# A change to a kernel

A Trainium2 kernel in Tile. Each change is traced through the code before it is run; then its result is given, and at the end why.

## The inputs

From the reference program:

~~~python
D_MODEL = 1024
BATCH = 1
SEQ = 256
DEPTH = 1
PLE_DIM = 256
EPS = 1e-6
SSD_HEADS = 16
SSD_HEAD_DIM = 64
SSD_INNER = SSD_HEADS * SSD_HEAD_DIM
SSD_GROUPS = 2
SSD_STATE = 64
SSD_CONV = 4
SSD_CHUNK = 128
SSD_CONV_CH = SSD_INNER + 2 * SSD_GROUPS * SSD_STATE
ATT_HEADS = 16
ATT_HEAD_DIM = 64
ATT_INNER = ATT_HEADS * ATT_HEAD_DIM
MOBA_BLOCK = 256
MOBA_TOPK = 3
MOBA_QCHUNK = 16
ROPE_THETA = 10000.0
IN_SPLITS = (SSD_INNER, SSD_CONV_CH, SSD_HEADS, ATT_INNER, ATT_INNER, ATT_INNER, D_MODEL, D_MODEL)
IN_WIDTH = 7440
N_GROUPS = 4
EXPERTS_PER_GROUP = 8
TOPK_IN_GROUP = 2
D_EXPERT = 256
CHUNK = 64
HEAD_SIZE = 64
D_RWKV = D_MODEL
N_RWKV_HEADS = D_RWKV // HEAD_SIZE
D_CONV = D_MODEL
CONV_WIDTH = 31
D_DECAY_LORA = 64
D_AAA_LORA = 64
D_GATE_LORA = 128
D_FF = 4 * D_MODEL
N_BRANCHES = 2
RMS_EPS = 1e-6
LN_EPS = 1e-5
GN_EPS = 64e-5
DECAY_OFFSET = 0.5
COL_RKV = 3 * D_RWKV
COL_GLU = 2 * D_CONV
COL_GATE = N_BRANCHES * D_MODEL
_drawn_inputs = setup_inputs
def setup_inputs(seed=0):
    out = dict(first_inputs(seed))
    for name, value in second_inputs(seed + 1).items():
        if name != "x":
            out[name + "_2"] = value
    return out
def setup_inputs(seed=0):
    import zlib
    import numpy as np
    out = dict(_drawn_inputs(seed))
    spreads = {}
    factors = {'b_router_group': 8.0,
     'b_router_expert': 3.037,
     'ple_norm_w': 5.988,
     'b_gate_2': 3.402,
     'aaa_a0_2': 4.016,
     'k_k_2': 47.617,
     'k_a_2': 3.591,
     'ln_x_g_2': 4.08,
     'ln_x_b_2': 8.0,
     'conv_b_2': 4.31,
     'conv_ln_g_2': 3.192,
     'conv_ln_b_2': 8.0,
     'norm_ff_g_2': 3.181}
    for name, (base, spread) in spreads.items():
        noise = np.random.default_rng([zlib.crc32(name.encode()), seed]).standard_normal(out[name].shape)
        drawn = base * np.exp(spread * noise) if base else spread * noise
        out[name] = __import__('jax').numpy.asarray(drawn.astype(out[name].dtype))
    for name, factor in factors.items():
        out[name] = (out[name] * factor).astype(out[name].dtype)
    return out
~~~

## The kernel

This version passes the check below. Parts that the changes do not touch are left out, as marked.

~~~python
from contextlib import ExitStack
import numpy as np
import concourse.bass as bass
import concourse.tile as tile
from concourse import mybir
from concourse._compat import with_exitstack
F32 = mybir.dt.float32
F32R = mybir.dt.float32r
BF = mybir.dt.bfloat16
I32 = mybir.dt.int32
AF = mybir.ActivationFunctionType
ALU = mybir.AluOpType
AX = mybir.AxisListType
T = 256
D = 1024
NEG = -1.0e30
# ... lines 17 to 59 left out
        self.at = {}
        self.n = 0
    def add(self, name, width):
        self.at[name] = (self.n, width)
# ... lines 64 to 70 left out
def pack(i):
# ... lines 72 to 101 left out
    d["w_ff2"] = np.ascontiguousarray(i["w_ff2_2"][0].reshape(8, 2, 2, 128, 2, 512).transpose(0, 4, 1, 3, 2, 5))
    d["w_l1"] = _cut(np.concatenate([i["decay_w1_2"][0], i["aaa_a1_2"][0], i["gate_g1_2"][0]], axis=1), 256)[0]
    d["w_l2"] = np.ascontiguousarray(np.concatenate([i["decay_w2_2"][0], i["aaa_a2_2"][0]], axis=0))
# ... lines 105 to 111 stand in the diff
    coff2, d["const2"] = _lay([(n, c[n]) for n in _CONST2_ORDER])
    cw = i["conv_w"][0]
    pc = [("anw", _col(i["attn_norm_w"][0])), ("snw", _col(i["ssd_norm_w"][0])),
          ("convb", _col(i["conv_b"][0])),
          ("convw", np.concatenate([_col(cw[j]) for j in range(4)], axis=1)),
          ("dskip", _col(np.repeat(i["d_skip"][0], 64))),
          ("alog", _rep(i["a_log"][0])),
          ("dtb", np.concatenate([i["dt_bias"][0].reshape(16, 1), np.zeros((112, 1), np.float32)], axis=0)),
          ("rbias", np.concatenate([_rep(i["b_router_group"][0]), _rep(i["b_router_expert"][0])], axis=1)),
          ("mnw", _col(i["moe_norm_w"][0])), ("plw", _col(i["ple_norm_w"][0])), ("mixw", _col(i["norm_mix_g_2"][0])),
# ... lines 122 to 132 left out
class Net:
    def __init__(self, ctx, tc, a, off, tap=None):
# ... lines 135 to 137 left out
        self.cst = ec(tc.tile_pool(name="cst", bufs=1))
        self.tmp = ec(tc.tile_pool(name="tmp", bufs=2))
        self.ps = ec(tc.tile_pool(name="ps", bufs=4, space=bass.MemoryType.PSUM))
        self.uid = 0
        self.rr = 0
    def pool(self, name, bufs=1, side="left"):
        return self.tc.tile_pool(name=name, bufs=bufs, side=side, reuse_waits="tile")
    def streams(self, name, raw, wsp):
        st = ExitStack()
        self.raw, self.wsp = (st.enter_context(self.pool(name + n, b)) for n, b in (("raw", raw), ("wsp", wsp)))
        return st
    def work(self, name, na8=1, na4=2):
        st = ExitStack()
        self.act = self.sub = st.enter_context(self.pool(name))
        self.na8, self.na4 = na8, na4
        return st
# ... lines 154 to 156 left out
    def name(self, s):
        self.uid += 1
        return f"{s}_{self.uid}"
    def a8(self, dt=F32, shape=(128, 8, 256), s="a"):
        return self.act.tile(list(shape), dt, name=self.name(s), tag="a8", bufs=self.na8)
    def t2(self, shape=(128, 512), dt=F32, s="t", bufs=6):
        return self.tmp.tile(list(shape), dt, name=self.name(s), tag="t2", bufs=bufs)
    def small(self, shape, dt=F32, s="s", bufs=8):
        n = int(np.prod(shape[1:]))
        assert n <= 64
        return self.tmp.tile(list(shape), dt, name=self.name(s), tag="sm", bufs=14)
    def bank(self, shape=(128, 512), tag="A", s="ps", dt=F32):
        return self.ps.tile(list(shape), dt, name=self.name(s), tag=tag, bufs=4)
    def P(self, name, j=0, n=1):
        o, w = self.off["p"][name]
        return self.par[:, o + j:o + j + n]
    def C(self, name):
        for key, t in (("c0", "const0"), ("c", "const"), ("c2", "const2")):
            if name in self.off[key]:
                o, w = self.off[key][name]
                return getattr(self, t)[:, o:o + w]
    def fetch(self, src, shape=(128, 2, 512)):
        r = self.raw.tile(list(shape), F32, name=self.name("raw"), tag="raw")
# ... lines 180 to 183 left out
        hi = self.wsp.tile(list(r.shape), F32R, name=self.name("whi"), tag="whi")
        lo = self.wsp.tile(list(r.shape), F32R, name=self.name("wlo"), tag="wlo")
# ... lines 186 to 188 left out
    def pieces(self, src, n=512):
        for p in range(4):
            yield (2 * p, 2) + self.split(self.fetch(src[p], (128, 2, n)))
    def pin(self, on=True):
# ... lines 193 to 197 left out
    def feat(self, xh, xl, src, n=4, tag="A", pieces=None, pin=lambda i: None):
        nc = self.nc
        out = [self.bank((128, 256), tag) for _ in range(n)]
        for k0, kn, hi, lo in (self.pieces(src, 128 * n) if pieces is None else pieces):
            for f in range(n):
                c = slice(f * 128, f * 128 + 128)
                for k in range(kn):
                    kt = k0 + k
# ... lines 206 to 209 left out
    def toks(self, xh, xl, src, tag="A", pin=lambda i: None):
        out = [self.bank((128, 512), tag) for _ in range(2)]
        for k0, kn, hi, lo in self.pieces(src):
            self.tok_piece(out, xh, xl, k0, k0, kn, hi, lo, 7, pin)
        return out
    def tok_piece(self, out, xh, xl, x0, k0, kn, hi, lo, last, pin=lambda i: None):
        nc = self.nc
        for tt in range(2):
            s = slice(tt * 128, tt * 128 + 128)
            for k in range(kn):
                kt = k0 + k
# ... lines 221 to 224 left out
        V = self.nc.vector
        V.tensor_scalar(r.bitcast(I32), v.bitcast(I32), -0.5, 1597463007.0, op0=ALU.mult, op1=ALU.add)
        for _ in range(3):
# ... lines 228 to 240 left out
        self.rsqrt(ss, r, self.small(tuple(ss.shape), s="sd"))
# ... lines 242 to 249 left out
        nc.vector.tensor_reduce(s2, ss, axis=AX.X, op=ALU.add)
# ... lines 251 to 253 left out
        V = nc.vector
# ... lines 255 to 257 left out
        V.tensor_scalar(k, f, float(np.log2(np.e)), MAGIC, op0=ALU.mult, op1=ALU.add)
        V.tensor_scalar(k, k, MAGIC, None, op0=ALU.subtract)
# ... lines 260 to 266 left out
        V.tensor_scalar(p, f, c[8], None, op0=ALU.mult)
# ... lines 268 to 270 left out
        V.tensor_scalar(e, k, 127.0, 8388608.0, op0=ALU.add, op1=ALU.mult)
        V.scalar_tensor_tensor(out, p, 1.0, e.bitcast(F32), op0=ALU.add, op1=ALU.mult)
    def diag(self, r, n=2):
        out = []
        for tt in range(n):
# ... lines 276 to 279 left out
    def transpose_chunk(self, X, c, xh, xl, wcol=None, dg=None):
# ... lines 281 to 301 left out
    def load_consts(self):
        nc, a = self.nc, self.a
        self.X = self.cst.tile([128, 2, 1024], F32, name="X", tag="xp")
        for tt in range(2):
            nc.sync.dma_start(self.X[:, tt, :], a["x"][:, tt, :])
        for n, pool in (("const0", self.cst), ("par", self.cst), ("const", self.c1)):
# ... lines 308 to 310 left out
        self.ident = self.C("ident")
    def rope_tables(self):
        nc = self.nc
        pos = self.act.tile([128, 256], I32, name="pos", tag="pos")
        nc.sync.dma_start(pos, self.a["pos"])
        self.identb = self.c1.tile([128, 128], BF, name="identb")
# ... lines 317 to 322 stand in the diff
        nc.vector.tensor_scalar(ang, posf, self.C("invf"), None, op0=ALU.mult)
        k = self.t2((128, 256), s="k")
        MAGIC = 12582912.0
        nc.vector.tensor_scalar(k, ang, float(1.0 / (2.0 * np.pi)), MAGIC, op0=ALU.mult, op1=ALU.add)
        nc.vector.tensor_scalar(k, k, MAGIC, None, op0=ALU.subtract)
        tp = 2.0 * np.pi
        c1 = float(np.float32(np.round(tp * 256) / 256))
        c2 = float(np.float32(np.round((tp - c1) * 2.0 ** 20) / 2.0 ** 20))
        c3 = float(np.float32(tp - c1 - c2))
        for c in (c1, c2, c3):
# ... lines 333 to 335 left out
        self.sinT = self.act.tile([128, 256], F32, name="sinT", tag="sinT")
        self.cosT = self.act.tile([128, 256], F32, name="cosT", tag="cosT")
# ... lines 338 to 347 left out
        nc.scalar.activation(t, ps, AF.Identity, scale=self.P("convw", 30 + ft), bias=self.P("convb", ft))
# ... lines 349 to 353 left out
    def softplus(self, out, x, shape):
        nc = self.nc
        V = nc.vector
# ... lines 357 to 359 left out
        V.tensor_tensor(t, t, x, op=ALU.min)
        self.exp_small(u, t, shape)
        V.tensor_scalar(t, u, 2.0, None, op0=ALU.add)
# ... lines 363 to 366 left out
        acc = self.small(shape, s="spa")
# ... lines 368 to 371 left out
        V.scalar_tensor_tensor(acc, s, 2.0, acc, op0=ALU.mult, op1=ALU.mult)
        V.tensor_scalar(t, x, 0.0, None, op0=ALU.max)
        V.tensor_tensor(out, acc, t, op=ALU.add)
    def ssd(self, xh, xl):
        nc, a = self.nc, self.a
        V, PE, S = nc.vector, nc.tensor, nc.scalar
        xbc = self.a8(s="xbc")
        bc = self.act.tile([128, 2, 256], F32, name="bc", tag="row")
# ... lines 380 to 389 left out
        def steps():
# ... lines 391 to 402 left out
            A = self.small((128, 16), s="A")
# ... lines 404 to 433 left out
        def heads(hp):
            zs, xdt = held("zs"), held("xdt")
            yg = zs
            py = self.bank((128, 256), "B")
            for j in range(2):
                h = 2 * hp + j
                g = h // 8
                pr = self.bank((128, 256), "B")
# ... lines 442 to 445 left out
                E = self.act.tile([128, 384], F32, name=self.name("E"), tag="E", bufs=3)
# ... lines 447 to 498 left out
    def attention(self, xh, xl):
        nc, a = self.nc, self.a
        V, PE, S = nc.vector, nc.tensor, nc.scalar
        scale = 0.125
# ... lines 503 to 508 left out
        def project(i, name):
            def f(c):
                raw = held(name)
# ... lines 512 to 520 left out
        def heads(hp):
            q, k, v, yh, yl = (held(n) for n in ("q", "k", "v", "ah", "al"))
            ps = [self.bank((128, 384), "B") for _ in range(2)]
            m = self.small((128, 4), s="m")
            for j in range(2):
# ... lines 526 to 529 left out
                PE.matmul(p[:, 128:384], q[r, hp, 128:256], k[r, hp, :], start=True, stop=False)
                PE.matmul(p[:, 256:384], self.identb, self.maskb, start=False, stop=True)
                V.tensor_reduce(m[:, j:j + 1], p[:, 0:128], axis=AX.X, op=ALU.max)
# ... lines 533 to 539 stand in the diff
                S.activation(P[:, j, 128:384], ps[j][:, 128:384], AF.Exp, scale=scale, bias=m[:, 2 + j:3 + j],
                             accum_out=z[:, 2 + j:3 + j])
            V.reciprocal(z, z)
            py = self.bank((128, 256), "B")
            for j in range(2):
                V.tensor_scalar(P[:, j, 0:128], P[:, j, 0:128], z[:, j:j + 1], None, op0=ALU.mult)
                V.tensor_scalar(P[:, j, 128:384], P[:, j, 128:384], z[:, 2 + j:3 + j], None, op0=ALU.mult)
                pt = self.bank((128, 384), "B")
                for b in range(3):
                    PE.transpose(pt[:, b * 128:b * 128 + 128], P[:, j, b * 128:b * 128 + 128], self.ident)
# ... lines 550 to 562 left out
        for ps in self.toks(xh, xl, wg[c]):
# ... lines 564 to 566 left out
        for tt, ps in enumerate(self.toks(yh, yl, wy[c])):
# ... lines 568 to 572 left out
    def mix1(self):
        nc, a = self.nc, self.a
        V, S = nc.vector, nc.scalar
        X = self.X
        ss = self.small((128, 2), s="ss")
        for tt in range(2):
            self.square_sum(X[:, tt, :], ss[:, tt:tt + 1], dve=bool(tt))
        dg = self.diag(self.rstd_of(ss))
        xh, xl = self.a8(F32R, s="xh"), self.a8(F32R, s="xl")
        for c in range(2):
            self.transpose_chunk(X, c, xh, xl, "anw", dg)
        self.tap("xh", xh)
        self.tap("xl", xl)
        parts, ssd = self.ssd(xh, xl)
        more, att = self.attention(xh, xl)
# ... lines 588 to 593 stand in the diff
            if op == "S":
                sh, sl = self.a8(F32R, s="sh"), self.a8(F32R, s="sl")
                self.split_act(ssd("zs"), sh, sl)
            elif op == "B":
                M = M or self.a8(shape=(128, 2, 1024), s="M")
                self.branch(M, arg[0], True, sh, sl, a["w_g"], a["w_sso"], xh, xl)
            elif op == "C":
                self.branch(M, arg[0], False, att("ah"), att("al"), a["w_g"][2:], a["w_ato"], xh, xl)
# ... lines 602 to 616 stand in the diff
            for tt in range(2):
                t = self.t2(s="xr")
                nc.gpsimd.dma_start(t, a["x"][:, tt, s])
                xr.append(t)
            for tt, ps in enumerate(self.toks(mh, ml, a["w_o"][c])):
                V.tensor_add(X1[:, tt, s], ps, xr[tt])
                self.square_sum(X1[:, tt, s], self.ss1[:, tt, c:c + 1])
            self.hT_chunk(X1, c)
        self.X1 = X1
        self.tap("X1", X1)
    def hT_chunk(self, X, c):
        nc = self.nc
        for fp in range(2 * c, 2 * c + 2):
            ps = self.bank((128, 2, 256), "B")
            for f in range(2):
                ft = 2 * fp + f
                for tt in range(2):
                    nc.tensor.transpose(ps[:, f, tt * 128:tt * 128 + 128], X[:, tt, ft * 128:ft * 128 + 128],
                                        self.ident)
            for f in range(2):
                ft = 2 * fp + f
                if f:
# ... lines 639 to 656 stand in the diff
        V, PE, S = nc.vector, nc.tensor, nc.scalar
        wr = self.wr
        ps = self.bank((128, 2, 36), "B")
        for tt in range(2):
            for kt in range(8):
                PE.matmul(ps[:, tt, :], hT[kt // 4][:, kt % 4, tt * 128:tt * 128 + 128], wr[:, kt, :], start=(kt == 0),
                          stop=(kt == 7))
        L = self.c1.tile([128, 2, 36], F32, name="L")
        for tt in range(2):
            V.scalar_tensor_tensor(L[:, tt, :], ps[:, tt, :], r[:, tt:tt + 1], self.P("rbias", 0, 36), op0=ALU.mult,
# ... lines 667 to 742 stand in the diff
                    for kt in range(8):
                        w = self.t2(s="wf")
                        nc.gpsimd.dma_start(w, a["w_gu"][bass.ds(q, 1), kt, e // 2, :, e % 2, :].rearrange("o p n -> (o p) n"))
                        for tt in range(2):
                            PE.matmul(gu[tt], hT[kt // 4][:, kt % 4, tt * 128:tt * 128 + 128], w, start=(kt == 0), stop=(kt == 7))
                    wd = [[self.t2(s="wf") for _ in range(2)] for _ in range(2)]
                    for kt in range(2):
                        for h in range(2):
                            nc.gpsimd.dma_start(wd[kt][h], a["w_dn"][bass.ds(q, 1), kt, h, e // 2, :, e % 2, :].rearrange(
# ... lines 752 to 758 stand in the diff
                        for f in range(2):
                            PE.transpose(pt[:, f * 128:f * 128 + 128], g[:, f * 128:f * 128 + 128], self.ident)
# ... lines 761 to 852 stand in the diff
            for f in range(2):
                PE.transpose(pt[:, f * 128:f * 128 + 128], g[:, f * 128:f * 128 + 128], self.ident)
            gT = self.act.tile([128, 384], F32, name=self.name("gT"), tag="E", bufs=3)
            V.tensor_copy(gT[:, 0:256], pt)
# ... lines 857 to 863 stand in the diff
            for h in range(2):
                yh, yl = (self.t2(dt=F32R, s="y") for _ in range(2))
                S.activation(yh, py[h], AF.Copy)
# ... lines 867 to 881 stand in the diff
    def ple_proj(self):
        nc, a = self.nc, self.a
        V, PE, S = nc.vector, nc.tensor, nc.scalar
        self.U = U = self.a8(shape=(128, 2, 1024), s="U")
        ph, pl = (self.t2((128, 2, 256), F32R, s="ps") for _ in range(2))
        S.activation(ph, self.p, AF.Copy)
        V.tensor_sub(pl, self.p, ph.bitcast(F32))
        for c in range(2):
            hi, lo = self.split(self.fetch(a["w_ple"][c]))
            for tt in range(2):
# ... lines 892 to 898 left out
                S.activation(U[:, tt, 512 * c:512 * c + 512], ps, AF.Copy)
    def ple(self):
        nc, a = self.nc, self.a
        V, PE, S = nc.vector, nc.tensor, nc.scalar
        X2 = self.X2
        xh, xl = self.a8(F32R, s="xh"), self.a8(F32R, s="xl")
        for c in range(2):
            self.transpose_chunk(X2, c, xh, xl, "plw")
        s2 = self.small((128, 2), s="s2")
        V.tensor_reduce(s2, self.ss2, axis=AX.X, op=ALU.add)
# ... lines 909 to 915 stand in the diff
            s = slice(512 * c, 512 * c + 512)
            for tt, ps in enumerate(self.toks(xh, xl, a["w_pg"][c])):
                g = self.t2(s="g")
                S.activation(g, ps, AF.Sigmoid, scale=r[:, tt:tt + 1])
# ... lines 920 to 922 left out
                V.tensor_mul(xw[:, tt, s], X2[:, tt, s], wrow[:, s])
                self.square_sum(xw[:, tt, s], sa[:, 1, tt, c:c + 1])
        sb = self.small((128, 2, 2), s="sb")
        V.tensor_reduce(sb, sa, axis=AX.X, op=ALU.add)
        V.tensor_scalar(sb, sb, 1.0 / D, None, op0=ALU.mult)
        v1, v2 = sb[:, 0, :], sb[:, 1, :]
# ... lines 929 to 936 left out
        for tt in range(2):
# ... lines 938 to 940 left out
    def a4(self, dt=F32, shape=(128, 4, 256), s="b"):
        return self.sub.tile(list(shape), dt, name=self.name(s), tag="a4", bufs=self.na4)
    def loras(self, xh, xl):
        nc, a = self.nc, self.a
        V, PE, S, G = nc.vector, nc.tensor, nc.scalar, nc.gpsimd
        def pieces():
            for h in range(4):
                src = self.fetch(a["w_l1"][h], (128, 2, 256))
# ... lines 949 to 955 left out
        ps = self.feat(xh, xl, None, pieces=pieces())
# ... lines 957 to 966 left out
        return self.sub.tile(list(shape), dt, name=self.name(s), tag="a2", bufs=9)
# ... lines 968 to 970 left out
        for f, ps in enumerate(self.feat(xh, xl, self.a["w_rkv"][2 * i + hf], pin=pin)):
# ... lines 972 to 977 left out
    def wkv_prep(self, hf, r, k, G):
        nc = self.nc
        V, PE, S = nc.vector, nc.tensor, nc.scalar
        KAP = float(np.exp(-0.5))
        H0, H1 = slice(0, 64), slice(64, 128)
        lw, w2, f0 = self.lor[0], self.w_l2, 4 * hf
# ... lines 984 to 993 left out
        for fp in range(2):
# ... lines 995 to 1013 left out
            E = self.t2((128, 2, 256), s="E1")
# ... lines 1015 to 1039 left out
    def inv_root(self, ps, mul, add, floor):
# ... lines 1041 to 1047 left out
        pt = self.bank((8, 256), "B")
        for tt in range(2):
# ... lines 1050 to 1054 left out
        ps = self.bank((128, 256), tag)
        for tt in range(2):
# ... lines 1057 to 1060 left out
        for tt in range(2):
# ... lines 1062 to 1068 left out
    def blocks(self, hf, AR, BK):
        nc = self.nc
        V, PE, S, G = nc.vector, nc.tensor, nc.scalar, nc.gpsimd
        H = lambda h: slice(64 * h, 64 * h + 64)
        wm = self.C("wmask")[:, None, :].to_broadcast([128, 4, 128])
        GG = self.sub.tile([128, 2, 4, 4, 128], F32, name=self.name("G"), tag="G")
# ... lines 1075 to 1080 left out
        sy, W = (self.sub.tile([128, 16, 16], F32, name=self.name(n), tag=n, bufs=1) for n in ("sy", "W"))
# ... lines 1082 to 1085 left out
        E = REC(nc)
# ... lines 1087 to 1098 left out
    def wkv(self, hf, AR, BK, v, fac, GG):
        nc = self.nc
        V, PE, S, G = nc.vector, nc.tensor, nc.scalar, nc.gpsimd
# ... lines 1102 to 1167 left out
        def step(c, St, T, uv, bt, nv):
            if c == 0:
                R = nv
            else:
# ... lines 1172 to 1175 left out
                R = w4("R", "R")
# ... lines 1177 to 1205 left out
        T, R = [], []
# ... lines 1207 to 1218 left out
        V, PE, S = nc.vector, nc.tensor, nc.scalar
# ... lines 1220 to 1249 left out
        G = self.nc.gpsimd
# ... lines 1251 to 1269 left out
        V, PE, S, G = nc.vector, nc.tensor, nc.scalar, nc.gpsimd
        cv = lambda n: self.keep.tile([128, 256], F32, name=self.name(n), tag="cv", bufs=5)
        pm = self.bank((128, 256), "A")
        for ft in range(8):
# ... lines 1274 to 1277 left out
        for ft in range(8):
# ... lines 1279 to 1285 left out
        for tt in range(2):
# ... lines 1287 to 1289 left out
        for ft in range(8):
# ... lines 1291 to 1295 left out
    def mix2(self, late):
        nc, a = self.nc, self.a
        V, PE, S, G = nc.vector, nc.tensor, nc.scalar, nc.gpsimd
# ... lines 1299 to 1309 left out
    def branches(self, xh, xl, y, up):
        nc, a = self.nc, self.a
        V, G = nc.vector, nc.gpsimd
# ... lines 1313 to 1325 left out
        k0, k1, gates, st = {}, {}, {}, [{}, {}]
# ... lines 1327 to 1374 left out
        for tt, ps in enumerate(self.toks(xh, xl, a["w_g2"][c], pin=pin)):
# ... lines 1376 to 1378 left out
    def glu(self, xh, xl, up, c, pin):
        nc, a = self.nc, self.a
        V, S, G = nc.vector, nc.scalar, nc.gpsimd
        sg = self.keep.tile([128, 4, 256], F32, name=self.name("sg"), tag="gt", bufs=4)
        for f, ps in enumerate(self.feat(xh, xl, a["w_glu"][2 + c], pin=pin)):
            S.activation(sg[:, f, :], ps, AF.Sigmoid)
        for f, ps in enumerate(self.feat(xh, xl, a["w_glu"][c])):
            V.tensor_mul(up[:, 4 * c + f, 30:286], ps, sg[:, f, :])
    def gated(self, gt, zh, zl, w, pin):
        for tt, ps in enumerate(self.toks(zh, zl, w, pin=pin)):
            self.nc.vector.tensor_mul(gt[:, tt], ps, gt[:, tt])
    def merge2(self, y, gates, post):
        nc, a = self.nc, self.a
        V, S, G = nc.vector, nc.scalar, nc.gpsimd
# ... lines 1393 to 1415 left out
    def ffn(self):
        nc, a = self.nc, self.a
        V, PE, S, G = nc.vector, nc.tensor, nc.scalar, nc.gpsimd
# ... lines 1419 to 1421 left out
        V.tensor_reduce(rf, self.ssf, axis=AX.X, op=ALU.add)
        V.tensor_scalar(rf, rf, 1.0 / D, 1e-6, op0=ALU.mult, op1=ALU.add)
        V.reciprocal(rf, rf)
        acc = [[self.bank(tag="A", s="acc") for _ in range(2)] for _ in range(2)]
# ... lines 1426 to 1435 left out
        for c in range(8):
            fh, fl = nxt
            if c < 7:
                nxt = hidden(c + 1)
            for h in range(2):
                for p in range(2):
# ... lines 1442 to 1448 stand in the diff
                s = slice(512 * h, 512 * h + 512)
                V.scalar_tensor_tensor(XC[:, tt, s], acc[tt][h], rf[:, tt:tt + 1], XC[:, tt, s], op0=ALU.mult,
                                       op1=ALU.add)
                self.square_sum(XC[:, tt, s], so[:, tt, h:h + 1])
        s2 = self.small((128, 2), s="s2")
        V.tensor_reduce(s2, so, axis=AX.X, op=ALU.add)
        r = self.rstd_of(s2)
        xw = self.t2(s="xw")
        G.tensor_mul(xw, XC[:, 0, 0:512], wrow[:, 0:512])
        for tt in range(2):
            for h in range(2):
                s = slice(512 * h, 512 * h + 512)
                if tt + h:
                    V.scalar_tensor_tensor(XC[:, tt, s], XC[:, tt, s], r[:, tt:tt + 1], wrow[:, s], op0=ALU.mult,
                                           op1=ALU.mult)
# ... lines 1464 to 1487 stand in the diff
        with n.pool("keep") as n.keep:
            n.x2 = [n.keep.tile([128, 8, 256], F32R, name=m, tag=m) for m in ("xh2", "xl2")]
            with n.work("p3", 5):
                n.ple()
            n.mix2(late)
        with n.work("p4", 1, 6):
            n.ffn()
    return n
def kernel(**inputs):
# ... lines 1497 to 1503 stand in the diff
    a["out"] = nc.dram_tensor("out_0", (T, D), F32, kind="ExternalOutput").ap()
    with tile.TileContext(nc) as tc:
        net(tc, a, off)
    r = _run(nc, [{"in_" + n: v for n, v in arrays.items()}], core_ids=[0])
    return r.results[0]["out_0"].reshape(1, T, D)
~~~

## The check

Each version is built for the chip and then run in the instruction-level simulator with its race detector on. The run must end, and the outputs must be finite and agree with the reference within bounds. A version can fail by a data race, a semaphore race, a deadlock, NaN or inf, wrong values, a read of memory that it has not written, or a refusal by the build. The simulator fills memory that was never written with NaN and refuses most reads of bytes that still belong to an earlier tile. Tile gives a tile its slot at its first write; tiles of one tag take their slots in the order in which the code first writes them, while other ready work may be reordered; a deadlock over slots is found when the kernel is built. The race detector takes semaphore waits and drains, with what follows from them, as order. Queue order serves between TensorE's matmuls and transposes, except in the row-tile case below; on another engine it does not order a compute instruction's write after an earlier compute instruction's read, whatever the distance. It also counts as data races, when nothing orders them, two engines on one PSUM bank and 32-partition quadrant, reads included; two matmuls from different row tiles of one tiling mode into one bank and quadrant; and two Pool instructions in which different Q7 cores both read or both write the same 16 partitions, the cores being counted from each operand's start partition. A wait on an engine's compute instruction covers its earlier compute instructions. Most reads of SBUF or PSUM bytes last written under another tensor's name are refused, padding included.

## Change 1, to the kernel above

~~~diff
--- before.py
+++ after.py
@@ -105,7 +105,7 @@
     d["w_l3"] = np.ascontiguousarray(i["gate_g2_2"][0])
     d["b_g2"] = np.ascontiguousarray(_rep(i["b_gate_2"][0]))
     d["rows"] = np.ascontiguousarray(np.stack([_rep(i[n].reshape(-1)) for n in
-                                               ("moe_norm_w", "final_norm_w", "norm_final_g_2")]))
+                                               ("final_norm_w", "norm_final_g_2")]))
     c = _consts()
     coff0, d["const0"] = _lay([(n, c[n]) for n in _CONST0_ORDER])
     coff, d["const"] = _lay([(n, c[n]) for n in _CONST_ORDER])
@@ -317,6 +317,9 @@
         nc.gpsimd.tensor_copy(self.identb, self.ident)
         self.maskb = self.c1.tile([128, 128], BF, name="maskb")
         nc.gpsimd.tensor_copy(self.maskb, self.C("mneg"))
+        self.onesb, self.ltb = (self.c1.tile([128, 128], BF, name=n) for n in ("onesb", "ltb"))
+        nc.gpsimd.tensor_copy(self.onesb, self.C("ones"))
+        nc.gpsimd.tensor_copy(self.ltb, self.C("trilt"))
         posf = self.t2((128, 256), s="posf")
         nc.vector.tensor_copy(posf, pos)
         ang = self.t2((128, 256), s="ang")
@@ -533,7 +536,8 @@
                 V.tensor_reduce(m[:, 2 + j:3 + j], p[:, 128:384], axis=AX.X, op=ALU.max)
             V.tensor_scalar(m, m, -scale, None, op0=ALU.mult)
             z = self.small((128, 4), s="z")
-            P = self.act.tile([128, 2, 384], F32, name=self.name("P"), tag="P", bufs=2)
+            P = self.act.tile([128, 1024], F32, name=self.name("P"), tag="P", bufs=2)[:, 0:768].rearrange(
+                "p (j t) -> p j t", j=2)
             for j in range(2):
                 S.activation(P[:, j, 0:128], ps[j][:, 0:128], AF.Exp, scale=scale, bias=m[:, j:j + 1],
                              accum_out=z[:, j:j + 1])
@@ -588,6 +592,7 @@
         parts.update(more)
         parts["r"] = self.rope_tables
         parts["P"] = self.expert_early
+        self.wi, self.early = 0, []
         M = None
         for tok in PROG1.split():
             op, arg = tok[0], [int(n) for n in tok[1:]]
@@ -602,15 +607,15 @@
             else:
                 parts[op](*arg)
         mh, ml = self.a8(F32R, s="mh"), self.a8(F32R, s="ml")
+        self.expert_early(4)
         for c in range(2):
             self.transpose_chunk(M, c, mh, ml)
+        self.expert_early(2)
         X1 = self.cst.tile([128, 2, 1024], F32, name="X1", tag="xp")
         self.ss1 = self.c1.tile([128, 2, 2], F32, name="ss1")
         self.hT = [self.mw.tile([128, 4, 256], F32, name=f"hT{c}", tag="mw") for c in range(2)]
         self.wr = self.c1.tile([128, 8, 36], F32, name="wr")
         nc.gpsimd.dma_start(self.wr, a["w_r"])
-        self.mrow = self.mw.tile([128, 1024], F32, name="mrow", tag="mw")
-        nc.gpsimd.dma_start(self.mrow, a["rows"][0])
         for c in range(2):
             s = slice(512 * c, 512 * c + 512)
             xr = []
@@ -639,18 +644,22 @@
                     nc.vector.tensor_scalar(self.hT[c][:, ft % 4, :], ps[:, f, :], self.P("mnw", ft), None, op0=ALU.mult)
                 else:
                     nc.scalar.activation(self.hT[c][:, ft % 4, :], ps[:, f, :], AF.Copy, scale=self.P("mnw", ft))
-    def first_max(self, v, n, m):
+    def first_max(self, v, shape, m, name):
         nc = self.nc
         V = nc.vector
         V.tensor_reduce(m, v, axis=AX.X, op=ALU.max)
-        eq, oh = (self.small((128, 2, n), s="fm") for _ in range(2))
-        ix = self.small((128, 2), s="ix")
-        io = self.C("iota")[:, None, 0:n].to_broadcast([128, 2, n])
-        V.tensor_tensor(eq, v, m.unsqueeze(2).to_broadcast([128, 2, n]), op=ALU.is_equal)
+        eq = self.small(shape, s="fm")
+        oh = self.c1.tile(list(shape), F32, name=name)
+        ix = self.small(shape[:-1], s="ix")
+        io = self.C("iota")[:, 0:shape[-1]]
+        for _ in shape[1:-1]:
+            io = io.unsqueeze(1)
+        io = io.to_broadcast(list(shape))
+        bc = lambda t: t.unsqueeze(len(shape) - 1).to_broadcast(list(shape))
+        V.tensor_tensor(eq, v, bc(m), op=ALU.is_equal)
         V.scalar_tensor_tensor(eq, eq, -64.0, io, op0=ALU.mult, op1=ALU.add)
         V.tensor_reduce(ix, eq, axis=AX.X, op=ALU.min)
-        V.tensor_scalar(ix, ix, 64.0, None, op0=ALU.add)
-        V.tensor_tensor(oh, io, ix.unsqueeze(2).to_broadcast([128, 2, n]), op=ALU.is_equal)
+        V.tensor_tensor(oh, eq, bc(ix), op=ALU.is_equal)
         return oh
     def route(self, hT, r):
         nc, a = self.nc, self.a
@@ -667,76 +676,67 @@
                                    op1=ALU.add)
         self.tap("L", L)
         sm = lambda sh, s: self.small(sh, s=s)
-        b8 = lambda t: t.unsqueeze(2).to_broadcast([128, 2, 8])
-        gl, el = L[:, :, 0:4], L[:, :, 4:36]
+        g4, g8, ge8 = (128, 2, 4), (128, 8), (128, 8, 8)
+        b8 = lambda t: t.unsqueeze(2).to_broadcast(list(ge8))
+        gl = L[:, :, 0:4]
+        el = self.c1.tile([128, 8, 8], F32, name="el")
+        V.tensor_copy(el.rearrange("p (t g) e -> p t (g e)", g=4), L[:, :, 4:36])
+        m1, m2 = sm(g8, "m1"), sm(g8, "m2")
+        o1 = self.first_max(el, ge8, m1, "o1")
+        e2 = sm(ge8, "e2")
+        V.scalar_tensor_tensor(e2, o1, NEG, el, op0=ALU.mult, op1=ALU.add)
+        o2 = self.first_max(e2, ge8, m2, "o2")
         gm, gs = sm((128, 2), "gm"), sm((128, 2), "gs")
-        goh = self.first_max(gl, 4, gm)
-        ge = sm((128, 2, 4), "ge")
-        V.tensor_tensor(ge, gl, gm.unsqueeze(2).to_broadcast([128, 2, 4]), op=ALU.subtract)
+        goh = self.first_max(gl, g4, gm, "goh").rearrange("p t g -> p (t g)")
+        sel = self.c1.tile([128, 2, 32], BF, name="sel")
+        se = sm(ge8, "se")
+        V.tensor_add(se, o1, o2)
+        V.tensor_tensor(sel.rearrange("p t (g e) -> p (t g) e", g=4), se, b8(goh), op=ALU.mult)
+        ge = sm(g4, "ge")
+        V.tensor_tensor(ge, gl, gm.unsqueeze(2).to_broadcast(list(g4)), op=ALU.subtract)
         S.activation(ge, ge, AF.Exp)
         V.tensor_reduce(gs, ge, axis=AX.X, op=ALU.add)
         gw = sm((128, 2), "gw")
         V.reciprocal(gw, gs)
-        pr = sm((128, 2, 32), "pr")
-        es = sm((128, 2, 8), "es")
-        for tt in range(2):
-            V.tensor_tensor(pr[:, tt, :].rearrange("p (e g) -> p e g", g=4),
-                            el[:, tt, :].rearrange("p (g e) -> p e g", g=4),
-                            goh[:, tt, None, :].to_broadcast([128, 8, 4]), op=ALU.mult)
-        V.tensor_reduce(es, pr.rearrange("p t (e g) -> p t e g", g=4), axis=AX.X, op=ALU.add)
-        m1, m2 = sm((128, 2), "m1"), sm((128, 2), "m2")
-        o1 = self.first_max(es, 8, m1)
-        e2 = sm((128, 2, 8), "e2")
-        V.scalar_tensor_tensor(e2, o1, NEG, es, op0=ALU.mult, op1=ALU.add)
-        o2 = self.first_max(e2, 8, m2)
-        w1, w2 = sm((128, 2), "w1"), sm((128, 2), "w2")
+        w1, w2 = sm(g8, "w1"), sm(g8, "w2")
         V.tensor_sub(w2, m2, m1)
         S.activation(w2, w2, AF.Exp)
         V.tensor_scalar(w1, w2, 1.0, None, op0=ALU.add)
         V.reciprocal(w1, w1)
-        V.tensor_mul(w1, w1, gw)
+        V.tensor_mul(w1.rearrange("p (t g) -> p t g", g=4), w1.rearrange("p (t g) -> p t g", g=4),
+                     gw.unsqueeze(2).to_broadcast(list(g4)))
+        V.tensor_mul(w1, w1, goh)
         V.tensor_mul(w2, w2, w1)
-        ew, se = sm((128, 2, 8), "ew"), sm((128, 2, 8), "se")
-        V.tensor_add(se, o1, o2)
-        V.tensor_tensor(ew, o1, b8(w1), op=ALU.mult)
+        comb = self.c1.tile([128, 2, 33], F32, name="comb")
+        V.tensor_tensor(o1, o1, b8(w1), op=ALU.mult)
         V.tensor_tensor(o2, o2, b8(w2), op=ALU.mult)
-        V.tensor_add(ew, ew, o2)
-        comb = self.c1.tile([128, 2, 32], F32, name="comb")
-        sel = self.c1.tile([128, 2, 32], F32, name="sel")
-        for out, v in ((comb, ew), (sel, se)):
-            for tt in range(2):
-                V.tensor_tensor(out[:, tt, :].rearrange("p (g e) -> p g e", g=4),
-                                goh[:, tt, :].unsqueeze(2).to_broadcast([128, 4, 8]),
-                                v[:, tt, None, :].to_broadcast([128, 4, 8]), op=ALU.mult)
+        V.tensor_add(comb[:, :, 0:32], o1.rearrange("p (t g) e -> p t (g e)", g=4),
+                     o2.rearrange("p (t g) e -> p t (g e)", g=4))
+        V.tensor_copy(comb[:, :, 32], r)
         self.tap("comb", comb)
         ps = self.bank((128, 3, 32), "B")
-        ones, lt = self.C("ones"), self.C("trilt")
-        for o, ls in ((0, (lt,)), (1, (ones, lt)), (2, (ones, ones))):
+        for o, ls in ((0, (self.ltb,)), (1, (self.onesb, self.ltb)), (2, (self.onesb, self.onesb))):
             for n, l in enumerate(ls):
                 PE.matmul(ps[:, o, :], l, sel[:, n, :], start=(n == 0), stop=(n == len(ls) - 1))
         rank = self.c1.tile([128, 2, 32], F32, name="rank")
         V.scalar_tensor_tensor(rank, ps[:, 0:2, :], 1.0, sel, op0=ALU.add, op1=ALU.mult)
-        V.tensor_scalar(rank, rank, -1.0, None, op0=ALU.add)
         cnt = sm((128, 1), "cnt")
         V.tensor_reduce(cnt, ps[:, 2, :], axis=AX.X, op=ALU.max)
         cnti = self.c1.tile([1, 1], I32, name="cnti")
         V.tensor_copy(cnti, cnt[0:1, :])
         return comb, rank, cnti
-    def overflow(self, hn, comb, rank, cnti):
+    def overflow(self, acc, comb, rank, cnti):
         nc, a, tc = self.nc, self.a, self.tc
         V, PE, S = nc.vector, nc.tensor, nc.scalar
         cv = nc.values_load(cnti[0:1, 0:1], min_val=0, max_val=256)
         with tc.If(cv > 32):
             wo = [self.c1.tile([128, 2, 36], F32, name=f"wo{i}") for i in range(2)]
             V.memset(wo[0], 0.0)
-            V.scalar_tensor_tensor(wo[0][:, :, 0:32], rank, 32.0, comb, op0=ALU.is_ge, op1=ALU.mult)
+            V.scalar_tensor_tensor(wo[0][:, :, 0:32], rank, 32.0, comb[:, :, 0:32], op0=ALU.is_gt, op1=ALU.mult)
+            for tt in range(2):
+                V.tensor_scalar(wo[0][:, tt, :], wo[0][:, tt, :], comb[:, tt, 32:33], None, op0=ALU.mult)
             V.memset(wo[1], 0.0)
             hT = self.hT
-            for ft in range(8):
-                pt = self.bank((128, 256), "B")
-                for tt in range(2):
-                    PE.transpose(pt[:, tt * 128:tt * 128 + 128], hn[:, tt, ft * 128:ft * 128 + 128], self.ident)
-                V.tensor_copy(hT[ft // 4][:, ft % 4, :], pt)
             with tc.For_i(0, 8) as q:
                 for e in range(4):
                     gu = [self.bank(tag="B") for _ in range(2)]
@@ -752,7 +752,7 @@
                                 "o p n -> (o p) n"))
                     for tt in range(2):
                         g = self.act.tile([128, 384], F32, name=self.name("go"), tag="E", bufs=3)
-                        S.activation(g[:, 0:256], gu[tt][:, 0:256], AF.Silu)
+                        S.activation(g[:, 0:256], gu[tt][:, 0:256], AF.Silu, scale=comb[:, tt, 32:33])
                         V.scalar_tensor_tensor(g[:, 0:256], g[:, 0:256], wo[0][:, tt, e:e + 1], gu[tt][:, 256:512],
                                                op0=ALU.mult, op1=ALU.mult)
                         pt = self.bank((128, 256), "B")
@@ -761,92 +761,98 @@
                         gT = self.act.tile([128, 384], F32, name=self.name("gT"), tag="E", bufs=3)
                         V.tensor_copy(gT[:, 0:256], pt)
                         for h in range(2):
-                            py = self.bank(tag="B")
                             for kt in range(2):
-                                PE.matmul(py, gT[:, kt * 128:kt * 128 + 128], wd[kt][h], start=(kt == 0),
-                                          stop=(kt == 1))
-                            x = self.X1[:, tt, 512 * h:512 * h + 512]
-                            V.tensor_add(x, py, x)
+                                PE.matmul(acc[tt][h], gT[:, kt * 128:kt * 128 + 128], wd[kt][h], start=False, stop=False,
+                                          skip_group_check=True)
                 V.tensor_copy(wo[1][:, :, 0:32], wo[0][:, :, 4:36])
                 V.tensor_copy(wo[0][:, :, 0:32], wo[1][:, :, 0:32])
-    def expert_piece(self, src):
-        nr = len(self.ring)
-        if self.wi < len(self.early):
-            w = self.early[self.wi]
+    def expert_fetch(self):
+        a, n = self.a, self.wi
+        q, k = divmod(n, 24)
+        src = a["w_gu"][q, k // 2, k % 2] if k < 16 else a["w_dn"][q, (k - 16) // 4, (k - 16) // 2 % 2, k % 2]
+        pool, tag = self.ring[n % len(self.ring)]
+        if tag != "a8":
+            w = pool().tile([128, 2, 512], F32, name=self.name("we"), tag=tag)
+        elif self.half is None:
+            self.half = self.a8(shape=(128, 4, 512), s="we")
+            w = self.half[:, 0:2]
         else:
-            pool, tag = self.ring[self.wi % nr]
-            w = pool.tile([128, 2, 512], F32, name=self.name("we"), tag=tag)
-            self.nc.sync.dma_start(w, src)
+            w, self.half = self.half[:, 2:4], None
+        self.nc.sync.dma_start(w, src)
         self.wi += 1
-        return w
-    def expert_early(self):
-        self.early = []
-        self.wi = 0
-        for i in range(NEARLY):
-            w = self.mw.tile([128, 2, 512], F32, name=self.name("we"), tag="mw")
-            self.nc.sync.dma_start(w, self.a["w_gu"][0, i // 2, i % 2])
-            self.early.append(w)
+        self.early.append(w)
+    def expert_early(self, *n):
+        for _ in range(int("".join(map(str, n)))):
+            self.expert_fetch()
+    def expert_piece(self):
+        if not self.early:
+            self.expert_fetch()
+        return self.early.pop(0)
     def moe(self):
         nc, a = self.nc, self.a
         V, PE, S = nc.vector, nc.tensor, nc.scalar
         X1 = self.X1
+        self.expert_early(NFIRST - self.wi)
         s2 = self.small((128, 2), s="s2")
         V.tensor_reduce(s2, self.ss1, axis=AX.X, op=ALU.add)
         r = self.rstd_of(s2)
-        hn = self.a8(shape=(128, 2, 1024), s="hn")
-        for tt in range(2):
-            S.activation(hn[:, tt, :], X1[:, tt, :], AF.Copy, scale=r[:, tt:tt + 1])
-            nc.gpsimd.tensor_mul(hn[:, tt, :], hn[:, tt, :], self.mrow)
         comb, rank, cnti = self.route(self.hT, r)
-        self.overflow(hn, comb, rank, cnti)
-        wsl = self.c1.tile([128, 8], F32, name="wsl")
+        wsl, rsl = (self.c1.tile([128, 8], F32, name=n) for n in ("wsl", "rsl"))
         acc = [[self.bank(tag="A", s="acc") for _ in range(2)] for _ in range(2)]
+        for h in range(2):
+            for tt in range(2):
+                PE.matmul(acc[tt][h], self.ident, X1[:, tt, 512 * h:512 * h + 512], start=True, stop=False,
+                          skip_group_check=True)
         io = self.C("iota")[:, None, :].to_broadcast([128, 4, 32])
         def gather(q):
-            Pm = self.act.tile([128, 2, 128], F32, name=self.name("Pm"), tag="Pm", bufs=2)
+            Pm = self.act.tile([128, 2, 128], F32, name=self.name("Pm"), tag=("sinT", "cosT")[q % 2])
             for tt in range(2):
-                V.tensor_tensor(Pm[:, tt, :].rearrange("p (e r) -> p e r", r=32), io,
-                                rank[:, tt, 4 * q:4 * q + 4].unsqueeze(2).to_broadcast([128, 4, 32]),
-                                op=ALU.is_equal)
-            xg = self.a4(shape=(128, 8, 128), s="xg")
+                V.scalar_tensor_tensor(Pm[:, tt, :].rearrange("p (e r) -> p e r", r=32), io, 1.0,
+                                       rank[:, tt, 4 * q:4 * q + 4].unsqueeze(2).to_broadcast([128, 4, 32]),
+                                       op0=ALU.add, op1=ALU.is_equal)
+            xg = self.act.tile([128, 8, 128], F32, name=self.name("xg"), tag="P", bufs=2)
             for f4 in range(2):
                 ps = self.bank((128, 4, 128), "B")
                 for f in range(4):
                     ft = 4 * f4 + f
                     for tt in range(2):
-                        PE.matmul(ps[:, f, :], hn[:, tt, ft * 128:ft * 128 + 128], Pm[:, tt, :], start=(tt == 0),
+                        PE.matmul(ps[:, f, :], X1[:, tt, ft * 128:ft * 128 + 128], Pm[:, tt, :], start=(tt == 0),
                                   stop=(tt == 1))
-                if f4:
-                    V.tensor_copy(xg[:, 4:8, :], ps)
-                else:
-                    S.activation(xg[:, 0:4, :], ps, AF.Copy)
+                V.tensor_mul(xg[:, 4 * f4:4 * f4 + 4, :], ps,
+                             self.P("mnw", 4 * f4, 4).unsqueeze(2).to_broadcast([128, 4, 128]))
             return Pm, xg
         def slots(q, Pm):
-            ps = self.bank((128, 288), "B")
+            ps = self.bank((128, 320), "B")
             for tt in range(2):
-                PE.matmul(ps[:, 0:32], Pm[:, tt, :], comb[:, tt, :], start=(tt == 0), stop=(tt == 1))
+                PE.matmul(ps[:, 0:33], Pm[:, tt, :], comb[:, tt, :], start=(tt == 0), stop=(tt == 1))
             for tt in range(2):
-                PE.transpose(ps[:, 32 + 128 * tt:160 + 128 * tt], Pm[:, tt, :], self.ident)
+                PE.transpose(ps[:, 64 + 128 * tt:192 + 128 * tt], Pm[:, tt, :], self.ident)
             wm = self.small((128, 32), s="wm")
             V.tensor_mul(wm, ps[:, 0:32], self.C("smask")[:, 32 * q:32 * q + 32])
+            V.tensor_copy(rsl[:, q:q + 1], ps[:, 32:33])
             V.tensor_reduce(wsl[:, q:q + 1], wm, axis=AX.X, op=ALU.add)
-            PT = self.act.tile([128, 256], F32R, name=self.name("PT"), tag="PT", bufs=2)
-            S.activation(PT, ps[:, 32:288], AF.Copy)
+            V.tensor_mul(wsl[:, q:q + 1], wsl[:, q:q + 1], rsl[:, q:q + 1])
+            PT = self.act.tile([128, 256], F32R, name=self.name("PT"), tag=("pos", "row")[q % 2])
+            S.activation(PT, ps[:, 64:320], AF.Copy)
             return PT
         nxt = gather(0)
         for q in range(8):
             Pm, xg = nxt
+            if q:
+                PT = slots(q, Pm)
             gu = self.bank(tag="B")
             for kt in range(8):
-                w = [self.expert_piece(a["w_gu"][q, kt, i]) for i in range(2)]
+                w = [self.expert_piece() for i in range(2)]
                 for e in range(4):
                     PE.matmul(gu[32 * e:32 * e + 32, :], xg[:, kt, 32 * e:32 * e + 32], w[e // 2][:, e % 2, :],
                               start=(kt == 0), stop=(kt == 7), skip_group_check=True)
-            PT = slots(q, Pm)
+            if q == 0:
+                self.overflow(acc, comb, rank, cnti)
+                PT = slots(q, Pm)
             if q < 7:
                 nxt = gather(q + 1)
             g = self.act.tile([128, 384], F32, name=self.name("ge"), tag="E", bufs=3)
-            S.activation(g[:, 0:256], gu[:, 0:256], AF.Silu)
+            S.activation(g[:, 0:256], gu[:, 0:256], AF.Silu, scale=rsl[:, q:q + 1])
             V.scalar_tensor_tensor(g[:, 0:256], g[:, 0:256], wsl[:, q:q + 1], gu[:, 256:512], op0=ALU.mult,
                                    op1=ALU.mult)
             pt = self.bank((128, 256), "B")
@@ -857,7 +863,7 @@
             py = [self.bank(tag="B") for _ in range(2)]
             for kt in range(2):
                 for h in range(2):
-                    w = [self.expert_piece(a["w_dn"][q, kt, h, i]) for i in range(2)]
+                    w = [self.expert_piece() for i in range(2)]
                     for e in range(4):
                         PE.matmul(py[h][32 * e:32 * e + 32, :], gT[:, kt * 128 + 32 * e:kt * 128 + 32 * e + 32],
                                   w[e // 2][:, e % 2, :], start=(kt == 0), stop=(kt == 1), skip_group_check=True)
@@ -867,15 +873,15 @@
                 V.tensor_sub(yl, py[h], yh.bitcast(F32))
                 for tt in range(2):
                     for n, y in enumerate((yh, yl)):
-                        PE.matmul(acc[tt][h], PT[:, tt * 128:tt * 128 + 128], y, start=(q == 0 and n == 0),
-                                  stop=(q == 7 and n == 1))
+                        PE.matmul(acc[tt][h], PT[:, tt * 128:tt * 128 + 128], y, start=False, stop=(q == 7 and n == 1),
+                                  skip_group_check=True)
         self.ss2 = self.cst.tile([128, 2, 2], F32, name="ss2")
         self.p = self.t2((128, 2, 256), s="p")
         nc.sync.dma_start(self.p, a["pT"])
         for h in range(2):
             for tt in range(2):
                 x = X1[:, tt, 512 * h:512 * h + 512]
-                V.tensor_add(x, acc[tt][h], x)
+                V.tensor_copy(x, acc[tt][h])
                 self.square_sum(x, self.ss2[:, tt, h:h + 1])
         self.X2 = X1
         self.tap("X2", X1)
@@ -909,7 +915,7 @@
         r = self.rstd_of(s2)
         self.ple_proj()
         wrow = self.act.tile([128, 1024], F32, name="wrow2", tag="row")
-        nc.gpsimd.dma_start(wrow, a["rows"][1])
+        nc.gpsimd.dma_start(wrow, a["rows"][0])
         xw = self.a8(shape=(128, 2, 1024), s="xw")
         sa = self.small((128, 2, 2, 2), s="sa")
         for c in range(2):
@@ -1442,7 +1448,7 @@
                     hi, lo = self.split(self.fetch(a["w_ff2"][c, h, p]))
                     self.tok_piece([acc[0][h], acc[1][h]], fh, fl, 2 * p, 4 * c + 2 * p, 2, hi, lo, 31)
         wrow = self.act.tile([128, 1024], F32, name="wrow3", tag="row")
-        G.dma_start(wrow, a["rows"][2])
+        G.dma_start(wrow, a["rows"][1])
         so = self.small((128, 2, 2), s="so")
         for tt in range(2):
             for h in range(2):
@@ -1464,24 +1470,24 @@
                 else:
                     S.activation(XC[:, tt, s], xw, AF.Copy, scale=r[:, tt:tt + 1])
                 nc.sync.dma_start(a["out"][128 * tt:128 * tt + 128, s], XC[:, tt, s])
-PROG1 = "X0 X1 T Z0 Z1 W D0 D1 Y5 Y6 Y0 Y1 Y2 v1 r Y3 Y4 Y7 N q0 q1 R0 k0 S k1 R1 v0 B1 A0 P A1 A2 B0 A3 A4 A5 A6 A7 C0 C1"
+PROG1 = "X0 X1 T Z0 Z1 W D0 D1 Y5 Y6 Y0 Y1 Y2 v1 r Y3 Y4 Y7 N q0 q1 R0 k0 S k1 R1 v0 B1 A0 P12 A1 A2 B0 A3 A4 A5 A6 A7 P6 C0 C1"
 PROG = "K0 L K2! K1 A0 B0 U0 C0 M0 U1 M0 M0 M0 M0 O0! R0 R1 R2! A1 P6 B1 M1 M1 M1 C2 C7! C3 G0 P4 G2! M1 C5 C1 M1 G3 O1 G1 S! D1 D0!"
 STEPS = "m0 p0,m1 p1 s0,m2 p2 s1,m3 p3 s2,s3"
 REC = lambda nc: nc.gpsimd
-NEARLY = 9
-NMORE = 11
+NEARLY = 12
+NFIRST = 38
 @with_exitstack
 def net(ctx, tc, a, off, tap=None, upto=99):
     n = Net(ctx, tc, a, off, tap)
-    with n.pool("mw", NEARLY + 3, side="right") as n.mw, n.pool("c1") as n.c1:
+    with n.pool("mw", NEARLY + 2, side="right") as n.mw, n.pool("c1") as n.c1:
         with n.streams("s1", 4, 3):
+            mw, raw, wsp = ((lambda p: lambda: p)(p) for p in (n.mw, n.raw, n.wsp))
+            n.ring = [(mw, "mw")] * NEARLY + [(None, "a8")] * 16 + [(raw, "raw")] * 4
+            n.ring += [(wsp, "whi"), (wsp, "wlo")] * 3 + [(mw, "mw")] * 2
+            n.half = None
             with n.work("p1", 8):
                 n.load_consts()
                 n.mix1()
-            with n.pool("mw2", NMORE) as mw2, n.work("p2", 1):
-                n.ring = [(n.mw, "mw")] * NEARLY + [(mw2, "mw2")] * NMORE
-                n.ring += [(n.raw, "raw"), (n.wsp, "whi"), (n.wsp, "wlo")] * 3 + [(n.raw, "raw")]
-                n.ring += [(n.mw, "mw")] * 3
                 n.moe()
     late = ctx.enter_context(ExitStack())
     with n.streams("s2", 3, 3):
@@ -1497,7 +1503,7 @@
     import concourse.bacc as _bacc
     from concourse.bass_utils import run_bass_kernel_spmd as _run
     arrays, off = pack(inputs)
-    nc = _bacc.Bacc("TRN2", target_bir_lowering=False, num_devices=1)
+    nc = _bacc.Bacc("TRN2", target_bir_lowering=False, num_devices=1, dynamic_dma_scratch_size=4096)
     a = {}
     for name, v in arrays.items():
         a[name] = nc.dram_tensor("in_" + name, v.shape, mybir.dt.from_np(v.dtype), kind="ExternalInput").ap()
~~~

### Trace

1. The diff, hunk by hunk.
 - `rows`: three planes become two.
 - `rope_tables`: bf16 copies `onesb`, `ltb` in `c1`.
 - `P` in attention: 1024-wide tile viewed as 768, tag `P`, two slots.
 - `mix1`: `wi`/`early` initialised there; calls `expert_early(4)` and `(2)`; `mrow` dropped from `mw`.
 - `first_max`: general shape, result in `c1`.
 - `route`: per-group top two, bf16 `sel`, `comb` 33 wide (column 32 = `r`), `rank` one-based with 0 for unselected.
 - `overflow`: unscaled `hT`, adds into `acc` banks.
 - `expert_fetch/early/piece`: ring of 40 over `mw`, `a8` halves, `raw`, `whi`/`wlo`.
 - `moe`: X1 seeded into `acc` by identity; `Pm`, `PT`, `xg` moved to tags `sinT/cosT`, `pos/row`, `P`; overflow moved after the first `gu`.
 - `ple`, `ffn`: row indices less one.
 - Program, pools: `P12`, `P6`, `mw` of 14 slots, no `p2`/`mw2`; DMA scratch 4096.

2. Row indices. Plane 0 is now `final_norm_w`, read as `a["rows"][0]`; plane 1 is `norm_final_g_2`, read as `[1]`. The plane removed was read only by the removed `mrow`. Closed.

3. Are `ones` and `trilt` loaded when `rope_tables` runs? `load_consts` loads `const0`, `par`, `const` before `mix1`. The old `route` read both constants in `moe`, before `s2`; the printed loads up to there are those same groups. The order lists are left out, but nothing points to `const2`. The Pool copies run over 128 partitions from partition 0, each to its own tile. 0 and 1 are exact in bf16.

4. Does `name=` separate tiles in `c1`? In `first_max` the variable is always `oh`, and `o1`, `o2`, `goh` are live together with one slot per tag. If the tag came from the variable, that would deadlock. `wo = [self.c1.tile(..., name=f"wo{i}") ...]` holds two live tiles of the same one-slot pool from one expression, both read in the copy pair, so the name gives the tag. Closed.

5. `first_max` by hand, shape (128,8,8). `io` is [128,1,8], broadcast to [128,8,8]; `bc(m)` is [128,8,1]. A maximum at e=3 and e=5 gives `eq` -61 and -59, others 0..7; `ix` = -61; only e=3 matches. The old +64 step is not needed. 64 elements meet `assert n <= 64`. For (128,2,4) the same holds.

6. Slots of `sm`, 14. First writes: m1, eq, ix, e2, m2, eq, ix, gm, eq, ix, se, ge, gs, gw, w2, w1, cnt, with `r` (and its helpers) before. At `w2`, the live ones are r, m1, m2, gw and the new w2; dead eq/ix tiles are free, and slots come from a free pool. No cycle.

7. Routing values. `o1*NEG + el` masks the first expert in each group. `w2` = exp(m2-m1) is at most 1; `w1` = gw*goh/(1+w2); w2 becomes w2*w1. `sel` is (o1+o2)*goh, so unselected groups are 0. `p (t g)` merges: t stride 32 = 4 groups of 8. `rank` = (earlier count + 1)*sel. For the first selected token it is 1, and slot 0 matches as `io + 1`. Unselected is 0 and matches none. Overflow uses `is_gt` 32 on the one-based rank, the same set as zero-based `>= 32`. In the rank instruction only `ps` is in PSUM, so the one-PSUM-input limit of the Trainium skill's PSUM page is kept.

8. Is `r` applied once to each factor? `xg` = gathered X1 times `mnw`, without r. `rsl` is column 32 through the one-hot `Pm`. Gate: `Silu(..., scale=rsl)`; up: `wsl*rsl`. Both get r once. An empty slot has rsl 0 and xg 0, so finite zero. Overflow: `scale=comb[:, tt, 32:33]` and `wo` times the same column; `hT` is X1 transposed times `mnw`. Consistent.

9. `slots` layout: 0:33 from matmul, 64:192 and 192:320 from transposes, 1280 bytes of a 2048-byte bank. Reads: 0:32, 32:33, 64:320; 33:63 is unread. The transposes may clear bits but not data, and the first group is finished.

10. `acc` banks. The first write is `self.ident` by X1, `start=True`, over all 512 columns and 128 partitions, so every bit is set. Overflow and the combine use `start=False`: they add. The final `tensor_copy` replaces the old add of X1, so X1 is counted once. Overflow is after the seed in code order and on the same tile. K is 128 everywhere, so there are no different row tiles.

11. B banks at overflow: outer `gu` stays live (read later by Silu), plus inner `gu[0]`, `gu[1]`, `pt`: 1+2+1 = 4 of 4. The removed `py` would have used more. For tt=1, `pt` takes the bank of the first after `gT` is copied. `gather(0)` banks have been evacuated by `xg`, read by the outer `gu`. `slots(0)` and `gather(1)` come after. Closed with no slack. For q>0: slots, gu, two gather banks, pt, two py; only `gu` lives long, and the two `py` come after it is read.

12. Ring counts. `P12` gives `arg` [1,2], joined to "12". Pieces 0..11 in `mw`; two `hT` make 14 of 14. `P6`: pieces 12..17 are three `a8` tiles. Live there: xh, xl, M, ah, al = 5, total 8 of 8; sh, sl ended with B0, q, k, v with A7. After C1, xh, xl, ah, al go: pieces 18..21 take two, mh and ml two; M+3+2+2 = 8. After the transposes M is free: pieces 22..23 take one, total 8. In `moe`, 38-24 = 14 pieces: 24..27 take two `a8` after mh, ml are read by `w_o`; 28..31 four `raw`; 32..37 three each of `whi`, `wlo`. Whether the omitted body of `branch` takes an `a8` is not shown; its printed `toks` calls use banks and streams.

13. Wrap: pieces 38, 39 need `mw` slots at q=1. Pieces 0..11 were read in q=0 and `hT` by overflow in q=0. Piece 52 opens an `a8` half pair; pieces 12 and 13 were read in q=0. Sixteen is even, so `half` is None at each leave. 8*24 = 192 fetches match 192 pieces; order k<16 is (kt,i), then (kt,h,i), as consumed.

14. New tags. `Pm` 1024 bytes equals sinT/cosT; `Pm(2)` waits for slots(0), which precedes gather(2). `PT` 1024 bytes fits `pos` (1024) and `row` (2048); q+2 waits for the combine of q, earlier in code. `xg` 4096 bytes equals the widened P, two slots. No cycle, and all are written whole before being read.

15. Space. p1 phase: mw +8192, P +2048, c1: 512 (bf16 pair) + 768 (el, o1, o2) + 32 + 32 - 128 + 32 = 1248. Sum 11488 bytes. The scratch reduction from the 16 KiB carveout frees 12288 if the number is per partition. The total base is left out. The Pool-queue DMAs printed move contiguous rows, 128 rows for 16 engines, so few descriptors each; the Trainium skill does not say what limit a 4 KiB ring sets.

16. Weighing: no fault follows from the printed lines. The riskiest access is overflow's use of `acc` with outer `gu` held; it closes by `start=True` on the identity matmuls and by four B banks exactly. The residue is tight `a8` slots, space and the smaller scratch. A pass is expected.

Verdict before the run: it passes the check (chance of passing: 77 in 100).

### Result

The version deadlocked.

~~~text
DeadlockException: Deadlock detected!
Tile Pm_702_3809 (needed by I-3810, InstTensorScalarPtr from kernel.py::810) is waiting for a slot of tag 'sinT' of pool 'p1' (bufs=1); all of that tag's slots are held by Pm_595_3325.
Tile Pm_737_3962 (needed by I-3963, InstTensorScalarPtr from kernel.py::810) is waiting for a slot of tag 'cosT' of pool 'p1' (bufs=1); all of that tag's slots are held by Pm_683_3694.
Tile we_748_4010 (needed by I-4011, InstDMACopy from kernel.py::781) is waiting for a slot of tag 'raw' of pool 's1raw' (bufs=4); all of that tag's slots are held by we_559_3192, we_560_3194, we_561_3196, we_562_3198.
Tile we_760_4055 (needed by I-4056, InstDMACopy from kernel.py::781) is waiting for a slot of tag 'whi' of pool 's1wsp' (bufs=3); all of that tag's slots are held by we_563_3200, we_565_3204, we_567_3208.
Tile we_761_4057 (needed by I-4058, InstDMACopy from kernel.py::781) is waiting for a slot of tag 'wlo' of pool 's1wsp' (bufs=3); all of that tag's slots are held by we_564_3202, we_566_3206, we_568_3210.
Tile ps_600_3416 (needed by I-3396, BassTileConditionalBlock from kernel.py::732) is waiting for a slot of tag 'B' of pool 'ps' (bufs=4); only 1 of that tag's slots is held (by ps_599_3349), but this control-flow block can't start until as many are free as its body uses.
Tile we_729_3912 (needed by I-3913, InstDMACopy from kernel.py::781) is waiting for a slot of tag 'mw' of pool 'mw' (bufs=14); all of that tag's slots are held by hT0_2986, hT1_2987, we_700_3801, we_701_3803, we_711_3843, we_712_3845, we_713_3851, we_714_3853, we_715_3859, we_716_3861, we_717_3867, we_718_3869, we_727_3904, we_728_3906.
Tile we_733_3934 (needed by I-3935, InstDMACopy from kernel.py::781) is waiting for a slot of tag 'a8' of pool 'p1' (bufs=8); all of that tag's slots are held by we_447_2630, we_510_2947, we_511_2950, we_516_2981, we_557_3186, we_558_3189, we_731_3920, we_732_3927.
[cut]
~~~

## Trying a fix

The root is the line on ps_600: the block at kernel.py::732 cannot start because too few slots of tag 'B' are free, though only ps_599 holds one of four. Counting names from Pm_595 gives xg 596, gather banks 597 and 598, then the outer gu 599 and the block's first gu 600. That gu is read only by the Silu and product after overflow, so it stays held. The unrolled body creates four bank tiles per e; the message implies it reserves all four slots. Step 11 counted only 1+2+1 live tiles. Moving `self.overflow` behind the first gu set this off; the other printed waits follow it, and the message is cut. The block must come before gu's first write but after the acc seed. Just after `gather(0)` supplies both.

~~~diff
--- before.py
+++ after.py
@@ -837,4 +837,5 @@
             return PT
         nxt = gather(0)
+        self.overflow(acc, comb, rank, cnti)
         for q in range(8):
             Pm, xg = nxt
@@ -848,5 +849,4 @@
                               start=(kt == 0), stop=(kt == 7), skip_group_check=True)
             if q == 0:
-                self.overflow(acc, comb, rank, cnti)
                 PT = slots(q, Pm)
             if q < 7:
~~~

The two banks of gather(0) are evacuated into xg without needing the block, so all four B slots can become free; gu is first written afterwards by the order within a tag. The acc seed still precedes the block, and hT is released after it, which lets the mw ring wrap. Remaining risks are faults the deadlock hid: the accumulation into acc inside the conditional loop, the smaller DMA scratch, and values. A pass is likelier than not. Chance of passing: 77 in 100.

The patched version passed the check.

The pass bears out the first cause: with the block ahead of gu's first write the deadlock is gone, and no further fault shows in the simulator (not run on a chip). The patch cures it, giving up the block's place behind the first gu's matmuls. "The block must come before gu's first write" is too strong: gu and pt allocated once before `tc.For_i` should shrink the body's demand to three banks.

## Why change 1 failed

Tile schedules an `If` block as one discrete unit, and the message adds that it waits until as many slots of a tag are free as its body uses. A bank that is held across the block and that the block does not use must therefore fit beside that whole demand, unless it can be released without the block. Before the change `overflow` was called ahead of `gather` and of every expert `gu`, so no bank of tag 'B' had to be held across it.

On a chip. The build stops while the instructions are being ordered, so no program exists and nothing reaches a chip.

The trace in hindsight. Step 11 went wrong. It counted "1+2+1 = 4 of 4" and let "for tt=1, `pt` takes the bank of the first after `gT` is copied", treating the block body like straight-line code whose slots come back one at a time. It assumed, without checking, that the block could start with only its peak of live banks free, so "Closed with no slack" should have stayed open.

Step 16 repeated this as "four B banks exactly". The byte sum in step 15 recounts correctly: 8192 + 2048 + 1248 = 11488. The patched version passed with the rest of the change in place, so the deadlock hid no second fault that the check can find.

To carry over. When a conditional block moves to a place where a tile of a tag it uses is still live, and that tile is released only by work behind the block, count the slots the body takes, fresh tiles of each unrolled pass included and the tag's `bufs` at most, against the slots free at its start. Peak liveness inside the body is not enough.
